# A change to a kernel

A Trainium2 kernel in raw Bass. Each change is traced through the code before it is run; then its result is given, and at the end why.

## The inputs

From the reference program:

~~~python
D_MODEL = 1024
BATCH = 1
SEQ = 512
DEPTH = 1
CHUNK = 64
ROPE_THETA = 10000.0
RMS_EPS = 1e-6
NEG_INF = -1e30
A_HEADS = 8
A_HEAD_DIM = 64
A_WIDTH = A_HEADS * A_HEAD_DIM
IDX_HEADS = 8
IDX_DIM = 64
IDX_ROPE_DIM = 32
TOPK_MAX = 256
SPARSE_Q_BLOCK = 32
B_HEADS = 8
B_NOPE_DIM = 64
B_ROPE_DIM = 32
B_QK_DIM = B_NOPE_DIM + B_ROPE_DIM
B_V_DIM = 64
B_WIDTH = B_HEADS * B_V_DIM
Q_LORA = 384
KV_LORA = 256
DENSE_Q_BLOCK = 128
D_MIX = A_WIDTH + B_WIDTH
IN_SPLITS = (A_WIDTH, A_WIDTH, A_WIDTH, A_WIDTH, IDX_HEADS * IDX_DIM, IDX_DIM, IDX_HEADS,
             Q_LORA, KV_LORA, B_ROPE_DIM, B_WIDTH)
D_IN = 4 * A_WIDTH + IDX_HEADS * IDX_DIM + IDX_DIM + IDX_HEADS + Q_LORA + KV_LORA + B_ROPE_DIM + B_WIDTH
DEPTH_2 = 4
N_MIXERS = 3
BLOCK = 128
N_BUCKETS = 32
MAX_DISTANCE = 128
N_BIAS_CH = 16
DA_HEADS = 8
DA_QK_DIM = 64
DA_V_DIM = 2 * DA_QK_DIM
SB_HEADS = 16
SB_DIM = D_MODEL // SB_HEADS
SW_Q_HEADS = 16
SW_KV_HEADS = 4
SW_DIM = 64
SW_WINDOW = 128
D_FF = 2752
def setup_inputs(seed=0):
    out = dict(first_inputs(seed))
    for name, value in second_inputs(seed + 1).items():
        if name != "x":
            out[name + "_2"] = value
    return out
def setup_inputs(seed=0):
    import zlib
    import numpy as np
    out = dict(_drawn_inputs(seed))
    spreads = {}
    factors = {'norm_gain': 3.956,
     'a_q_norm': 8.0,
     'a_k_norm': 8.0,
     'b_q_latent_norm': 8.0,
     'b_kv_latent_norm': 8.0,
     'b_q_norm': 8.0,
     'b_k_norm': 8.0,
     'sw_sinks_2': 64.0,
     'rel_bias_2': 2.798,
     'attn_norm_2': 8.0,
     'ffn_norm_2': 8.0,
     'da_lambda_2': 8.0,
     'da_subln_2': 8.0,
     'sw_w_qkv_2': 5.435,
     'ffn_conv_b_2': 8.0}
    for name, (base, spread) in spreads.items():
        noise = np.random.default_rng([zlib.crc32(name.encode()), seed]).standard_normal(out[name].shape)
        drawn = base * np.exp(spread * noise) if base else spread * noise
        out[name] = __import__('jax').numpy.asarray(drawn.astype(out[name].dtype))
    for name, factor in factors.items():
        out[name] = (out[name] * factor).astype(out[name].dtype)
    return out
~~~

## The kernel

This version passes the check below. Parts that the changes do not touch are left out, as marked.

~~~python
from contextlib import ExitStack
from itertools import chain as joined
import math
import numpy as np
import concourse.bass as bass
from concourse import mybir
F32 = mybir.dt.float32
F32R = mybir.dt.float32r
ALU = mybir.AluOpType
ACT = mybir.ActivationFunctionType
AX = mybir.AxisListType
P = 128
S = 512
D = 1024
KT = D // P
TT = S // P
# ... lines 17 to 21 left out
A_HEADS, A_DIM = 8, 64
IDX_HEADS, IDX_DIM = 8, 64
B_HEADS, B_NOPE, B_ROPE = 8, 64, 32
B_QK = B_NOPE + B_ROPE
# ... lines 26 to 28 left out
LAST = F_TILES - 1
HALF = 64
DOWN_K = (8, 8, 6)
UP_PIECES = F_TILES
DOWN_PIECES = 4 * len(DOWN_K)
N_CH = 16
SLOTS = 3
TOEP = 640
# ... lines 37 to 42 left out
BAND = [(P * max(i - 1, 0), P * min(i + 1, 2)) for i in range(TT)]
# ... lines 44 to 47 left out
C_NORM0 = 0
# ... lines 49 to 52 left out
C_LATENT = C_SUBLN + 2
C_HEAD = C_LATENT + 5
# ... lines 55 to 68 left out
    def at(self, name, k):
        return self.base.get(name, 0) + k
    def after(self, **signals):
        return Stage({**self.base, **{k: self.base.get(k, 0) + v for k, v in signals.items()}}, self.totals)
    def slot(self, name, k, n):
        return (self.base.get(name, 0) + k) % n
PAIRS = 8
PAIRS_B = B_HEADS // 2
def pair_scores(p):
    if p < PAIRS_B:
        return [(j, i) for j in range(2) for i in range(TT)]
    return [(j, i) for i in range(TT) for j in range(2)]
# ... lines 81 to 97 stand in the diff
ROOTS = {"q_latent": (0, 0, TT), "q_b": (1, 0, 32), "kv_latent": (2, 32, TT), "k_b": (3, 32, 32),
         "k_a": (4, 0, 32), "q_a": (5, 32, 32)}
TILES = KT
# ... lines 101 to 112 left out
def plan_stages():
    def residual(parts, last=False):
# ... lines 115 to 119 left out
    def linear(pieces, units, **extra):
        return {"piece": pieces, "unit_ready": units, "unit_taken": units, **extra}
# ... lines 122 to 137 left out
    plan = [("first", {"xh_ready": KT, "xl_ready": KT, "sq_ready": KT, "sq_added": KT - 1}),
            ("norm_in", norm),
            ("index_q", linear(3, 8, **rtok)),
            ("latents_q", linear(1, 2)),
            ("expand_q", linear(2, UQ_UNITS)),
# ... lines 143 to 149 stand in the diff
                      "pv_done": PAIRS, "o_taken": PAIRS, "oh_ready": PAIRS, "ol_ready": PAIRS}),
            ("w_out", residual(1))]
    for l in range(N_LAYERS):
        plan.append((f"norm_a{l}", norm))
        plan.append((f"mix{l}", mix(MIXER[l])))
# ... lines 155 to 161 left out
    stages, at = {}, {}
# ... lines 163 to 167 left out
def piece_ends(stages):
    ends = []
    for name, b in stages.items():
        for j in range(b.totals.get("piece", 0)):
            if name.startswith("mix"):
                ends.append(("pu_ready", b.at("pu_ready", 2 * j + 2)))
            elif name.startswith("down"):
                g, c = divmod(j, len(DOWN_K))
                last = c == len(DOWN_K) - 1
                ends.append(("unit_ready", b.at("unit_ready", 2 * g + 2)) if last else
                            ("part_used", b.at("part_used", g * (len(DOWN_K) - 1) + c + 1)))
            elif name.startswith("expand"):
                ends.append(("unit_ready", b.at("unit_ready", 8 if name == "expand_kv" else 4 * j + 4)))
            elif name == "heads":
                ends.append(("unit_ready", b.at("unit_ready", 2 * j + 2)) if j % 2 else
# ... lines 183 to 188 stand in the diff
                ends.append(("unit_ready", b.at("unit_ready", 2 * j + 2)))
    return ends
def project_bank(m, unit):
    return m.turn[:, 512 * (unit - 2):512 * (unit - 1)] if unit in (2, 3) else m.ring[unit % 2][:]
def index_banks(m):
    return [m.turn[:, 0:512], m.turn[:, 512:1024], m.turn[:, 1024:1536], m.out[:]]
class Memory:
    def __init__(self, nc, ctx):
# ... lines 197 to 201 left out
        self.raw = [self.keep(f"raw{i}", [P, 2048]) for i in range(SLOTS)]
        self.whi = [self.keep(f"whi{i}", [P, 2048], F32R) for i in range(SLOTS)]
        self.wlo = [self.at(f"wlo{i}", [P, 2048], self.place[f"raw{i}"], F32R) for i in range(SLOTS)]
        self.cols = self.keep("cols", [P, N_COLS])
        self.ident = self.keep("ident", [P, P])
# ... lines 207 to 223 left out
        consts = base + 49152
# ... lines 225 to 227 left out
        self.relb = self.at("relb", [32, N_CH], consts + 3136)
        self.onehot = self.at("onehot", [32, TOEP], consts + 3264)
# ... lines 230 to 232 left out
        self.q_a = self.at("q_a", [P, TT, 4, P], o)
        self.k_a = self.at("k_a", [P, TT, 4, P], o + 8192)
        self.v_a = self.at("v_a", [P, TT, 4, P], o + 16384)
        self.q_i = self.at("q_i", [P, TT, 4, P], o + 24576)
        self.gate = self.at("gate", [P, KT, S], o + 32768)
        self.k_b = self.at("k_b", [P, B_HEADS, TT, B_QK], o + 49152)
# ... lines 239 to 242 left out
        self.q_b = self.at("q_b", [P, B_HEADS, TT, B_QK], o + 71296)
        self.rows = self.at("rows", [P, N_ROWS], o + 83584)
# ... lines 245 to 254 left out
        self.ct_l = [self.at(f"ct_l{k}", [P, S], at[1], F32R) for k, at in enumerate(ct_at)]
        self.csq = [self.at(f"csq{k}", [P, S], at[2]) for k, at in enumerate(ct_at)]
        self.tmp_a = self.at("tmp_a", [P, 2048], o + 32768)
        self.sq_b = [self.at(f"sq_b{i}", [P, 32, B_QK], o + 12288 * i) for i in range(2)]
# ... lines 259 to 270 left out
        self.qp = [self.at(f"qp{i}", [P, S], o + 63104 + 4096 * i) for i in range(2)]
        self.kp = [self.at(f"kp{i}", [P, S], o + 65152 + 4096 * i) for i in range(2)]
# ... lines 273 to 303 left out
        self.sp = [self.at(f"sp{i}", [P, PACKED], o + 69632 + 5120 * i) for i in range(2)]
# ... lines 305 to 320 left out
        self.ring = [psum(f"ring{i}", 512) for i in range(4)]
# ... lines 322 to 330 left out
    def at(self, name, shape, offset, dt=F32):
        self.place[name] = offset
        return self.nc.alloc_sbuf_tensor_at(name, shape, dt, offset=offset)
# ... lines 334 to 340 left out
def three_passes(pe, out, w_hi, w_lo, x_hi, x_lo, first, last, weights_stationary=True):
    passes = [(w_hi, x_hi), (w_hi, x_lo), (w_lo, x_hi)]
    if not weights_stationary:
        passes = [(x_hi, w_hi), (x_hi, w_lo), (x_lo, w_hi)]
    for n, (stationary, moving) in enumerate(passes):
        ins = pe.matmul(out, stationary, moving, start=first and n == 0, stop=last and n == 2)
    return ins
def tensor_program(pe, m, st, plan):
    def wait_piece(b, k):
        pe.wait_ge(m["lo_done"], b.at("piece", k))
    def wait_unit_free(b, k):
        if b.at("unit_taken", k) >= 4:
            pe.wait_ge(m["unit_taken"], b.at("unit_taken", k) - 3)
    def feature_group(slot, half, k, x, out):
        w = slice(k * 256 + half * P, k * 256 + (half + 1) * P)
        return three_passes(pe, out, m.whi[slot][:, w], m.wlo[slot][:, w], *x, k == 0, k == KT - 1)
    def first_piece(b, nb, signal):
        wait_piece(b, 0)
        slot = b.slot("piece", 0, SLOTS)
        out = [m.ring[b.slot("unit_ready", half, 4)][:] for half in range(2)]
        for half in range(2):
# ... lines 362 to 368 left out
        for half in range(2):
            feature_group(slot, half, KT - 1, X[KT - 1], out[half]).then_inc(m[signal], 1)
# ... lines 371 to 373 left out
    def feature_piece(b, j, xs):
        wait_piece(b, j)
        slot = b.slot("piece", j, SLOTS)
        for half in range(2):
            wait_unit_free(b, 2 * j + half)
            out = m.ring[b.slot("unit_ready", 2 * j + half, 4)][:]
            for k in range(KT):
                ins = feature_group(slot, half, k, xs[k], out)
            ins.then_inc(m["unit_ready"], 1)
    def token_group(slot, t, k, out):
        w = slice(k * 256, (k + 1) * 256)
        tok = slice(t * P, (t + 1) * P)
# ... lines 386 to 389 left out
        slot = b.slot("piece", j, SLOTS)
        for half in range(2):
# ... lines 392 to 397 left out
    X = [(m.xh[:, k, :], m.xl[:, k, :]) for k in range(KT)]
# ... lines 399 to 402 left out
        for lo, n in ((0, 512), (512, TOEP - 512)):
            ins = pe.matmul(m.turn[0:N_CH, lo:lo + n], m.relb[:], m.onehot[:, lo:lo + n], start=True, stop=True)
        ins.then_inc(m["diag_made"], 1)
    def turn_r(b):
        pe.wait_ge(m["r_ready"], b.at("r_ready", 0))
        for t in range(TT):
            ins = pe.transpose(m.out[:, t * P:(t + 1) * P], m.r[:, t * P:(t + 1) * P], m.ident[:])
        ins.then_inc(m["r_turned"], 1)
# ... lines 411 to 424 stand in the diff
        turn_r(b)
        token_half(b, 1, 3, 1)
        pe.wait_ge(m["unit_taken"], b.at("unit_taken", 2))
        for t in range(TT):
            ins = pe.transpose(m.ring[0][:, MISC * t:MISC * (t + 1)], m.misc_f[0:MISC, t * P:(t + 1) * P],
# ... lines 430 to 441 left out
    def index_turn(n):
        bank = index_bank(n)
        for t in range(TT):
            src = m.kdup[:, t, :] if n == 0 else m.q_i[:, t, n - 1, :]
            ins = pe.transpose(bank[:, t * P:(t + 1) * P], src, m.ident[:])
        ins.then_inc(m["ix_ready"], 1)
    def latent_sums(out, tiles):
        for t in range(TT):
            for k in tiles:
                ins = pe.matmul(out[:, t:t + 1], m.csq[k][:, t * P:(t + 1) * P], m.ones[:, 0:1],
                                start=k == tiles[0], stop=k == tiles[-1])
# ... lines 453 to 472 stand in the diff
            slot, c = b.slot("piece", j, SLOTS), j % 2
            for t in range(TT):
                unit, tok = 2 * (j - c) + t, slice(t * P, (t + 1) * P)
# ... lines 476 to 490 left out
    def index_pair(k):
        f, i = k // (TT - 1), 1 + k % (TT - 1)
        pe.wait_ge(m["ix_taken"], f + 2)
        for j in range(2):
            part = slice(64 * j, 64 * j + 64)
            pe.matmul(index_bank(INDEX_TURNS + 2 * k + j)[:, 0:CAUSAL_W[i]], m.qip[f][part, i * P:(i + 1) * P],
                      m.kip[part, 0:CAUSAL_W[i]], start=True, stop=True).then_inc(m["ix_ready"], 1)
    def expand_q(b):
# ... lines 499 to 502 left out
        pe.wait_ge(m["ct_hi"], 6)
        pe.wait_ge(m["unit_taken"], b.at("unit_taken", 0))
        sums = latent_sums(m.ring[b.slot("unit_ready", 3, 4)][:, 384:388], (2, 3, 4))
        for n in range(UQ_UNITS):
# ... lines 507 to 509 left out
            expand_unit(b, n, j, t, 0, 384, 384, [(2, 4), (0, 2), (1, 3)], sums)
            for k in some_after(TURNS_AFTER, n, ahead):
                index_turn(k)
# ... lines 513 to 525 stand in the diff
            wait_unit_free(b, UNITS[key])
# ... lines 527 to 542 stand in the diff
                else:
                    half = slice(64 * j, 64 * j + 64)
                    q, k = m.qp[0][half, :], m.kp[0][half, :]
# ... lines 546 to 552 left out
        def pv(p):
# ... lines 554 to 556 left out
            for kk in range(TT):
                at = TURN_BASE[kk]
                for j in range(2):
                    c = 64 * (2 * (p % PAIRS_B) + j)
# ... lines 561 to 574 stand in the diff
            if s >= 2:
                pv(s - 2)
            if 1 <= s < PAIRS + 1:
# ... lines 578 to 608 left out
    def residual(b, xs_of, parts, first=0):
        split = "ol_ready" if len(parts) == 1 else "hl_ready"
        tiles = sum(parts)
        for g in range(first, 4):
            for c, nk in enumerate(parts):
# ... lines 614 to 616 left out
                for half in range(2):
# ... lines 618 to 620 left out
                    for k in range(nk):
                        w = slice(k * 256 + half * P, k * 256 + (half + 1) * P)
                        kk = sum(parts[:c]) + k
                        if g == 0 and half == 0:
                            pe.wait_ge(m[split], b.at(split, kk + 1 - tiles))
# ... lines 626 to 682 left out
    def score_pair(b, t, i, qs, ks, lo, n):
        for j in range(2):
# ... lines 685 to 689 left out
            part = slice(64 * j, 64 * j + 64)
# ... lines 691 to 693 left out
        for at, to in places:
# ... lines 695 to 782 left out
    def mix_window(b, nb, ob):
# ... lines 784 to 801 left out
        for t in range(TILES + 2):
            if t < TILES:
                work.fill_to(starts[t])
                pe.wait_ge(m["pu_taken"], b.at("pu_taken", WINDOW_Q_UNIT[t] + 1))
                for i in range(TT):
                    lo, n = BAND[i]
# ... lines 808 to 825 left out
        slot, unit = b.slot("piece", LAST, SLOTS), 2 * LAST
# ... lines 827 to 832 left out
    for name in plan:
        b = st[name]
        if name == "first":
            pe.wait_ge(m["set_up"], 1)
# ... lines 837 to 844 stand in the diff
            heads(b)
        elif name.startswith("latents"):
            feature_piece(b, 0, X)
        elif name == "expand_q":
# ... lines 849 to 864 left out
def pool_program(pool, m, b, n_pieces):
# ... lines 866 to 870 left out
    for p in range(1, n_pieces):
# ... lines 872 to 874 left out
        slot = p % SLOTS
        pool.wait_ge(m["hi_done"], p)
        for q in range(4):
            part = slice(512 * q, 512 * q + 512)
            ins = pool.tensor_tensor(m.wlo[slot][:, part], m.raw[slot][:, part], m.whi[slot][:, part].bitcast(F32),
                                     ALU.subtract)
# ... lines 881 to 897 stand in the diff
    sp.dma_start(rearranged(m.lam_in, "p a b c -> p (a b c)"),
                 bass.AP(tensor=rows2.tensor, offset=N_CH, ap=[[0, P], [1, 512]])).then_inc(m["consts"], 16)
    sp.dma_start(m.trig_a[:], d["trig_a"]).then_inc(m["consts"], 16)
    sp.dma_start(m.trig_b[:], d["trig_b"]).then_inc(m["consts"], 16)
    sp.dma_start(m.chunk[:], d["chunk"]).then_inc(m["consts"], 16)
    for p in range(SLOTS, len(ends)):
        signal, count = ends[p - SLOTS]
# ... lines 905 to 911 stand in the diff
        if p >= n_pieces:
            return
        act.wait_ge(m[f"raw{p % SLOTS}"], 16 * (p // SLOTS + (p % SLOTS > 0)))
        act.activation(m.whi[p % SLOTS][:], m.raw[p % SLOTS][:], ACT.Copy).then_inc(m["hi_done"], 1)
    def split_x(b, k, gain):
        act.activation(m.xh[:, k, :], m.h[:, k, :], ACT.Copy,
                       scale=m.cols[:, gain + k:gain + k + 1]).then_inc(m["xh_ready"], 1)
    def square(b, k):
        if k >= 3:
            act.wait_ge(m["sq_added"], b.at("sq_added", k - 2))
        dst = m.var[:] if k == 0 else m.sq[:, k % 2, :]
        act.activation(dst, m.h[:, k, :], ACT.Square).then_inc(m["sq_ready"], 1)
# ... lines 924 to 939 stand in the diff
    def norm(b):
        act.wait_ge(m["var_ready"], b.at("var_ready", 1))
# ... lines 942 to 945 left out
        n, at, groups = ROOTS[name]
# ... lines 947 to 955 left out
    def spread_diagonals():
        act.wait_ge(m["row_stored"], 32)
        for name, n in (("diag", TOEP), ("band", 384)):
            src = bass.AP(tensor=d[f"{name}_row"].tensor, offset=0, ap=[[n, N_CH], [0, P], [1, n]])
            act.dma_start(d[f"{name}_store"], src).then_inc(m["bias_stored"], 16)
    def latent_tile(b, u, k):
        gain = m.cols[:, C_LATENT + k:C_LATENT + k + 1]
        act.wait_ge(m["unit_ready"], b.at("unit_ready", u + 1))
        unit = m.ring[b.slot("unit_ready", u, 4)]
        act.activation(m.ct_h[k][:], unit[:], ACT.Copy, scale=gain).then_inc(m["ct_hi"], 1)
        act.activation(m.csq[k][:], unit[:], ACT.Square).then_inc(m["ct_hi"], 1)
    def latents_q(b):
        act.wait_ge(m["unit_taken"], b.at("unit_taken", 0))
        latent_tile(b, 0, 2)
        split_hi(b, 2)
        latent_tile(b, 1, 3)
    def latents_kv(b):
# ... lines 973 to 978 stand in the diff
        act.wait_ge(m["unit_ready"], b.at("unit_ready", u + 1))
        for t in range(2 * (u % 2), 2 * (u % 2) + 2):
            unit = m.ring[b.slot("unit_ready", u, 4)][:, 256 * (t % 2):256 * (t % 2) + 256]
            ins = act.activation(dst[:, t, lo:lo + 256], unit, ACT.Copy, scale=m.rtok[:, t:t + 1])
# ... lines 983 to 990 left out
        for u, unit in enumerate((2, 3, 6, 7)):
# ... lines 992 to 995 left out
    def index_relu(k):
        i = 1 + k % (TT - 1)
        for j in range(2):
            n = INDEX_TURNS + 2 * k + j
            act.wait_ge(m["ix_ready"], n + 1)
            if k >= TT - 1:
                act.wait_ge(m["acced"], 2 * (k - (TT - 1)) + j + 1)
            act.activation(m.relu[j][i - 1][:], index_banks(m)[n % 4][:, 0:CAUSAL_W[i]],
                           ACT.Relu).then_inc(m["ix_taken"], 1)
    def expand_q(b):
# ... lines 1006 to 1008 left out
        for n in range(UQ_UNITS):
            j, t = divmod(n, TT)
            act.wait_ge(m["unit_ready"], b.at("unit_ready", n + 1))
            act.activation(m.q_b[:, 4 * j:4 * j + 4, t, :],
                           m.ring[b.slot("unit_ready", n, 4)][:, 0:384].rearrange("p (h c) -> p h c", c=B_QK),
                           ACT.Copy, scale=m.latent_scale[:, 1, t:t + 1]).then_inc(m["unit_taken"], 1)
            for k in some_after(PAIRS_AFTER, n):
                index_relu(k)
            if n == 2:
# ... lines 1018 to 1026 stand in the diff
        act.wait_ge(m["unit_taken"], b.at("unit_taken", 0))
        for n in range(KV_UNITS):
            t, half = divmod(n, 2)
# ... lines 1030 to 1033 left out
            act.activation(m.v_b[:, t, 256 * half:256 * half + 256].rearrange("p (h c) -> p h c", c=64),
                           unit[:, :, B_NOPE:128], ACT.Copy, scale=scale).then_inc(m["unit_taken"], 1)
            if n == 3:
                split_hi(b, 2)
        act.wait_ge(m["unit_taken"], b.at("unit_taken", KV_UNITS))
        act.wait_ge(m["kr_ready"], 1)
        square_heads(m.sq_b[0], m.k_b)
    def square_heads(dst, x):
        act.activation(dst[:], rearranged(x, "p h t c -> p (h t) c"), ACT.Square).then_inc(m["squared"], 1)
    def silu(b, unit, u):
        gate = m.gate[:, (u + 4) % 8, :]
        act.wait_ge(m["unit_taken"], b.at("unit_taken", unit + 1))
        act.activation(gate, gate, ACT.Silu).then_inc(m["gate_ready"], 1)
    def gates(b):
        act.preload_act_table_set("silu_and_others")
# ... lines 1049 to 1055 stand in the diff
            act.wait_ge(m["unit_ready"], b.at("unit_ready", u + 1))
            act.activation(x[:, t], m.ring[b.slot("unit_ready", u, 4)][:].rearrange("p (f c) -> p f c", c=P), ACT.Copy,
                           scale=m.rtok[:, t:t + 1]).then_inc(m["unit_taken"], 1)
        def squares(x):
            act.wait_ge(m["unit_taken"], b.at("unit_taken", 4 if x is m.k_a else 8))
            if x is m.q_a:
                act.wait_ge(m["ssv_ready"], ROOTS["k_a"][0] + 1)
# ... lines 1063 to 1088 left out
    def attn(b):
        def exps(p):
            for j, i in pair_scores(p):
                act.wait_ge(m["unit_taken"], b.at("unit_taken", UNITS[("score", p, j, i)] + 1))
# ... lines 1093 to 1095 left out
        def take_turned(p, j):
# ... lines 1097 to 1099 left out
            act.activation(m.at_1[j][:], m.turn[:, 0:PACKED], ACT.Copy).then_inc(m["at_ready"], 1)
        def out_high(p):
            act.wait_ge(m["o_taken"], b.at("o_taken", p + 1))
            act.activation(m.o1h[(p + 4) % 8][:], m.ot[p % 2][:], ACT.Copy).then_inc(m["oh_ready"], 1)
# ... lines 1104 to 1117 left out
    def load_bias(h):
        src = bass.AP(tensor=d["diag_store"].tensor, offset=2 * h * P * TOEP + P - 1,
                      ap=[[TOEP - 1, P], [P * TOEP, 2], [1, S]])
        act.dma_start(m.toep[h % 2][:], src).then_inc(m[f"toep{h % 2}"], 16)
# ... lines 1122 to 1131 left out
    def mix_diff(b, layer):
# ... lines 1133 to 1137 left out
        for t in range(TILES + 2):
            hi_at(b, "diff", t, 0)
            if 1 <= t < TILES + 1:
# ... lines 1141 to 1143 left out
                act.activation(m.aT[(t - 1) % 2][:], m.turn[:, 0:PACKED], ACT.Copy).then_inc(m["at_ready"], 1)
# ... lines 1145 to 1170 left out
    def mix_stick(b):
        act.dma_start(m.strict[:], d["strict"]).then_inc(m["strict_landed"], 16)
        split_hi(b, 2)
        def softplus(h):
            t, j = divmod(h, 2)
            sp = m.sp[j][:]
# ... lines 1177 to 1188 left out
        def weights(h):
# ... lines 1190 to 1209 left out
    def mix_window(b):
        for q in range(4):
            src = bass.AP(tensor=d["band_store"].tensor, offset=4 * q * P * 384 + P - 1,
# ... lines 1213 to 1216 left out
        def weights(h):
# ... lines 1218 to 1236 left out
    def residual(b, parts, gain, mixer=False):
# ... lines 1238 to 1248 left out
    def up(b):
        act.preload_act_table_set("silu_and_others")
        for t in range(UP_PIECES):
            split_hi(b, t + 2)
            act.wait_ge(m["conv_cols"], b.at("conv_cols", t + 1))
            cols, taps = m.conv[t % 2], m.taps[t % 2]
            rows = HALF if t == LAST else P
            for g in range(1 if t == LAST else 2):
                act.wait_ge(m["unit_taken"], b.at("unit_taken", 2 * t + (2 if t == LAST else g + 1)))
                act.activation(taps[g][:], m.u[g][:], ACT.Identity, scale=cols[:, 4 * g + 2:4 * g + 3],
                               bias=cols[:, 4 * g + 3:4 * g + 4]).then_inc(m["tap2"], 1)
            act.wait_ge(m["tap0"], b.at("tap0", 2 * t + 1))
            act.activation(taps[0][0:rows, :], taps[0][0:rows, :], ACT.Silu).then_inc(m["silu"], 1)
# ... lines 1262 to 1270 left out
        elif name in FIRST:
# ... lines 1272 to 1287 left out
def vector_program(dve, m, st, plan):
# ... lines 1289 to 1299 left out
    def split_lo(b, k, gain):
        dve.wait_ge(m["xh_ready"], b.at("xh_ready", k + 1))
        dve.scalar_tensor_tensor(m.xl[:, k, :], m.h[:, k, :], m.cols[:, gain + k:gain + k + 1],
                                 m.xh[:, k, :].bitcast(F32), ALU.mult, ALU.subtract).then_inc(m["xl_ready"], 1)
    def add_square(b, k):
        dve.wait_ge(m["sq_ready"], b.at("sq_ready", k + 1))
        if k == 0:
            return
        if k >= 2:
            dve.wait_ge(m["sq_added"], b.at("sq_added", k - 1))
        dve.tensor_tensor(m.var[:], m.var[:], m.sq[:, k % 2, :], ALU.add).then_inc(m["sq_added"], 1)
    def ring(b, k):
        return m.ring[b.slot("unit_ready", k, 4)]
    def wait_unit(b, k):
# ... lines 1314 to 1326 stand in the diff
        chain(dve.tensor_tensor(m.lam_prod[:], m.lam_in[:, :, 0:4:2, :], m.lam_in[:, :, 1:4:2, :], ALU.mult))
        dve.tensor_reduce(m.lam_sum[:], rearranged(m.lam_prod, "p a b c -> p (a b) c"), AX.X,
                          ALU.add).then_inc(m["lam_sum"], 1)
# ... lines 1330 to 1337 left out
        for slot, layer in enumerate(l for l in range(N_LAYERS) if MIXER[l] == "diff"):
# ... lines 1339 to 1366 left out
    def newton(name):
        n, at, groups = ROOTS[name]
        part = slice(at, at + groups)
# ... lines 1370 to 1374 left out
    def head_sums(name, squared, sq, width):
        n, at, groups = ROOTS[name]
        part = slice(at, at + groups)
# ... lines 1378 to 1390 left out
    def gain_tables(tables, trig, half, gains):
        w = 2 * half
        for table, at in zip(tables, gains):
            row = lambda lo, n: m.rows[:, at + lo:at + lo + n].unsqueeze(1).broadcast_to([P, TT, n])
            own.done(dve.tensor_tensor(table[:, :, 0:w], trig[:, :, 0:w], row(0, w), ALU.mult))
            own.done(dve.tensor_tensor(table[:, :, w:w + half], trig[:, :, w:w + half], row(half, half), ALU.mult))
# ... lines 1397 to 1403 stand in the diff
        latent_low(b, 0, 4)
        wait_unit(b, 1)
        dve.tensor_copy(m.misc_f[0:MISC, :], m.ring[1][0:MISC, :]).then_inc(m["unit_taken"], 1)
# ... lines 1407 to 1429 left out
    def latents_q(b):
        latent_low(b, 0, 2)
        latent_low(b, 1, 3)
        for n in range(INDEX_TURNS):
            dve.wait_ge(m["ix_ready"], n + 1)
            dst = m.kip if n == 0 else m.qip[n - 1]
            dve.tensor_copy(dst[:], index_banks(m)[n % 4]).then_inc(m["ix_taken"], 1)
    def latent_scale(name, summed, sums, x, width):
        at = ROOTS[name][1]
# ... lines 1439 to 1444 left out
    def index():
        n = 0
        for k in range(INDEX_PAIRS):
            f, i = k // (TT - 1), 1 + k % (TT - 1)
            for j in range(2):
                h = 2 * f + j
                dve.wait_ge(m["ix_taken"], INDEX_TURNS + n + 1)
                src, w = m.relu[j][i - 1][:], m.wsc[:, i, h:h + 1]
                if h == 0:
                    ins = dve.tensor_scalar(m.acc[i][:], src, w, None, ALU.mult)
                else:
                    dve.wait_ge(m["acced"], n if j else n - 2 * (TT - 1) + 2)
                    ins = dve.scalar_tensor_tensor(m.acc[i][:], src, w, m.acc[i][:], ALU.mult, ALU.add)
                ins.then_inc(m["acced"], 1)
                n += 1
        dve.wait_ge(m["acced"], n)
        for i in range(1, TT):
            diag = m.acc[i][:, P * i:P * i + P]
            own.done(dve.tensor_tensor(diag, diag, m.chunk[:, 3 * P:S], ALU.subtract))
        own.settle()
# ... lines 1465 to 1472 left out
    def expand_q(b):
        sums = ring(b, 3)[:, 384:388]
# ... lines 1475 to 1481 left out
    def expand_kv(b):
# ... lines 1483 to 1490 left out
        dve.tensor_copy(m.c1[:], m.wsc[:, :, 0]).then_inc(m["qkb_ready"], 1)
# ... lines 1492 to 1501 left out
    def take_gate(b, unit, u):
        wait_unit(b, unit)
# ... lines 1504 to 1512 stand in the diff
        for i in range(1, TT):
            own.done(dve.max(m.w8[:, i - 1, :], left[i - 1]))
        own.settle()
        for i in range(1, TT):
            own.done(dve.match_replace(m.mask[:, BLOCK_OFF[i]:BLOCK_OFF[i] + CAUSAL_W[i]], m.w8[:, i - 1, :],
                                       left[i - 1], PICKED))
    def make_mask():
        own.settle()
        own.done(dve.tensor_copy(m.mask[:, 0:P], m.chunk[:, 3 * P:S]))
        own.done(dve.tensor_scalar(m.mask[:, P:PACKED], m.mask[:, P:PACKED], PICKED / 2, BIG, ALU.is_gt, ALU.mult))
        own.settle()
    def attn(b):
        def scores(p):
            for j, i in pair_scores(p):
                if p >= 2:
                    dve.wait_ge(m["turned"], b.at("turned", 2 * p - 2 if p >= PAIRS_B else 2 * (p - 2) + j + 1))
# ... lines 1529 to 1534 left out
        def take_reciprocal(p, j):
            last = max(n for n, u in enumerate(pair_scores(p)) if u[0] == j)
            dve.wait_ge(m["exped"], b.at("exped", 8 * p + last + 1))
            dve.reciprocal(m.rl[:, p % 2, j, :], m.lsum[:, p % 2, j, :]).then_inc(m["rl_ready"], 1)
        def normalise(p):
            dve.wait_ge(m["rl_ready"], b.at("rl_ready", 2 * p + 1))
            for i in range(TT):
                row = m.e_1[p % 2][0][:, BLOCK_OFF[i]:BLOCK_OFF[i] + CAUSAL_W[i]]
# ... lines 1543 to 1559 stand in the diff
        def low(p):
            f = (p + 4) % 8
# ... lines 1562 to 1583 stand in the diff
            if 2 <= s < PAIRS + 2:
                gate(s - 2)
    def take_v(b, unit, v, half):
# ... lines 1587 to 1605 left out
    def mix_diff(b, layer):
        slot = MIXER[:layer].count("diff")
# ... lines 1608 to 1612 left out
        for t in range(TILES + 2):
# ... lines 1614 to 1633 left out
            if 2 <= t:
                h = t - 2
                dve.wait_ge(m["oh_ready"], b.at("oh_ready", h + 1))
                dve.scalar_tensor_tensor(m.ol[:, h, :], m.od[h % 3][:], scale, m.oh[:, h, :].bitcast(F32), ALU.mult,
                                         ALU.subtract).then_inc(m["ol_ready"], 1)
# ... lines 1639 to 1665 left out
    def take_low(b, t):
        dve.wait_ge(m["oh_ready"], b.at("oh_ready", t + 1))
        dve.tensor_tensor(m.ol[:, t, :], m.out[:], m.oh[:, t, :].bitcast(F32), ALU.subtract).then_inc(m["ol_ready"], 1)
    def mix_stick(b):
# ... lines 1670 to 1672 left out
        def sums(h):
            z, sp = m.z[h % 4], m.sp[h % 2]
# ... lines 1675 to 1706 left out
    def mix_window(b):
        def take(unit):
# ... lines 1709 to 1716 left out
            else:
                dve.wait_ge(m["pu_ready"], b.at("pu_ready", unit + 1))
                for g in range(2):
                    src = slice(64 * g, 64 * g + 64)
# ... lines 1721 to 1740 left out
        for unit in range(3):
# ... lines 1742 to 1773 left out
                dve.tensor_tensor(m.h[:, k, :], ring(b, k)[:], m.h[:, k, :], ALU.add).then_inc(m["unit_taken"], 1)
# ... lines 1775 to 1778 left out
    def conv_tap(b, n, g, y, shift, tap):
        cols = m.conv[n // 2 % 2]
        signal, before = (("tap1", "tap2"), ("tap0", "tap1"))[shift - 1]
# ... lines 1782 to 1784 left out
    def up(b, layer):
        for t in range(UP_PIECES):
            cols, taps = m.conv[t % 2], m.taps[t % 2]
# ... lines 1788 to 1795 left out
                dve.tensor_tensor(m.u[g][:], ring(b, 2 * t + g)[:], m.r[:], ALU.mult).then_inc(m["unit_taken"], 1)
# ... lines 1797 to 1812 left out
        dve.tensor_tensor(m.u[0][:], ring(b, n)[:], m.r[:], ALU.mult).then_inc(m["unit_taken"], 2)
# ... lines 1814 to 1840 left out
        elif name in FIRST:
# ... lines 1842 to 1859 left out
def build(nc, d, out, stop=None):
    stages, ends = plan_stages()
# ... lines 1862 to 1868 left out
    d["diag_store"] = nc.dram_tensor("diag_store", [N_CH, P, TOEP], F32).ap()
    d["band_store"] = nc.dram_tensor("band_store", [N_CH, P, 384], F32).ap()
# ... lines 1871 to 1897 left out
def piece(w):
# ... lines 1899 to 1921 left out
def weight_pieces(x):
    w = x["w_in"][0]
    q_a, k_a, v_a, g_a, q_i, k_i, w_i, c_q, c_kv, k_r, g_b = np.split(
# ... lines 1925 to 1927 left out
    for part in (rest, q_i, c_q[:, :256]):
# ... lines 1929 to 1932 left out
    for part in (k_a, q_a, v_a):
        out += [piece(part[:512]), piece(part[512:])]
    for part in (g_b, g_a):
        out += column_pieces(part)
    out += column_pieces(np.concatenate([x["w_out"][0][512:], x["w_out"][0][:512]]))
    for l in range(N_LAYERS):
# ... lines 1939 to 1946 left out
        for c in range(0, D, 256):
            k = 0
            for nk in DOWN_K:
                rows = np.zeros((nk * P, 256), w.dtype)
# ... lines 1951 to 1957 left out
def column_vectors(x):
    tiles = lambda v: v.reshape(-1, P).T
    parts = [tiles(x["norm_gain"][0])]
# ... lines 1961 to 1976 left out
    return np.concatenate(parts, axis=1)
def rope_table(dims, theta=10000.0):
    half = dims // 2
# ... lines 1980 to 1994 left out
    before = (i[None] < i[:, None]).astype(np.float32)
# ... lines 1996 to 2016 left out
~~~

## The check

Each version is built for the chip and then run in the instruction-level simulator with its race detector on. The run must end, and the outputs must be finite and agree with the reference within bounds. A version can fail by a data race, a semaphore race, a deadlock, NaN or inf, wrong values, a read of memory that it has not written, or a refusal by the build. The simulator fills memory that was never written with NaN and refuses most reads of bytes that still belong to an earlier tile.

## Change 1, to the kernel above

~~~diff
--- before.py
+++ after.py
@@ -81,17 +81,23 @@
 def pair_preps(p):
     return [(x, j) for j in range(2 if p < PAIRS_B else 1) for x in ("q", "k")]
 def pair_units():
-    order = [("prep", 0, *u) for u in pair_preps(0)] + [("gate", 6), ("gate", 7)]
+    order = [("gate", 6), ("gate", 7)]
     for p in range(PAIRS):
         order += [("score", p, *u) for u in pair_scores(p)]
         if p + 1 < PAIRS:
             order += [("prep", p + 1, *u) for u in pair_preps(p + 1)]
     return {u: n for n, u in enumerate(order)}
 UNITS = pair_units()
+GATES = [("gate", 0)]
+for u in range(1, 6):
+    GATES += [("gate", u)] + [("prep", 0, *x) for x in pair_preps(0)[u - 1:u]]
+GATE_UNITS = {u: n for n, u in enumerate(GATES)}
 INDEX_TURNS, INDEX_PAIRS = 5, 4 * (TT - 1)
 KV_UNITS, UQ_UNITS = 8, 8
 TURNS_AFTER = (1, 0, 0, 0, 0, 0, 0, 0)
 PAIRS_AFTER = (0, 1, 2, 2, 2, 2, 2, 1)
+FIRST_PARTS = ((0, 1), (1, 2), (2, 4), (4, 6), (6, 8))
+SQUARED_AFTER = ((), (), (0, 1), (2, 3), (), (4, 5, 6, 7))
 def some_after(table, unit, first=0):
     done = first + sum(table[:unit])
     return range(done, done + table[unit])
@@ -143,7 +149,7 @@
             ("latents_kv", linear(1, 2)),
             ("expand_kv", linear(1, KV_UNITS)),
             ("heads", linear(6, 12, half_used=3)),
-            ("gates", linear(3, 6)),
+            ("gates", linear(3, len(GATES))),
             ("attn", {"piece": 1, "unit_ready": len(UNITS), "unit_taken": len(UNITS), "gate_ready": 8,
                       "exped": 8 * PAIRS, "rl_ready": 2 * PAIRS,
                       "normed": TT * PAIRS, "normed_1": TT * PAIRS, "turned": 2 * PAIRS, "at_ready": 2 * PAIRS,
@@ -183,6 +189,8 @@
                             ("half_used", b.at("half_used", j // 2 + 1)))
             elif name == "index_q":
                 ends.append(("unit_ready", b.at("unit_ready", (2, 4, 8)[j])))
+            elif name == "gates":
+                ends.append(("unit_ready", b.at("unit_ready", GATE_UNITS[("gate", 2 * j + 1)] + 1)))
             elif name == "attn":
                 ends.append(("unit_ready", b.at("unit_ready", UNITS[("gate", 7)] + 1)))
             else:
@@ -411,14 +419,14 @@
     def index_q(b):
         out = [m.ring[half][:] for half in range(2)]
         for k in range(KT):
-            pe.wait_ge(m["first_lo"], k // 2 + 1)
+            pe.wait_ge(m["first_lo"], [lo <= k < hi for lo, hi in FIRST_PARTS].index(True) + 1)
             pe.wait_ge(m["xl_ready"], k + 1)
             for half in range(2):
                 ins = feature_group(0, half, k, X[k], out[half])
                 if k == KT - 1:
                     ins.then_inc(m["unit_ready"], 1)
         square_sum(st["norm_in"])
-        pe.wait_ge(m["consts"], N_CONSTS)
+        pe.wait_ge(m["hot_landed"], 3 * 16)
         bias_diagonals(b)
         wait_piece(b, 1)
         token_half(b, 1, 2, 0)
@@ -453,20 +461,23 @@
                 if (t, k) == (TT - 1, tiles[-1]):
                     ins.then_inc(m["latent_summed"], 1)
                 yield
-    def expand_unit(b, n, j, t, lo, cols, width, tiles, sums):
-        wait_unit_free(b, n)
+    def expand_unit(b, n, j, t, lo, cols, width, tiles, sums=iter(()), first=True, last=True):
+        if first:
+            wait_unit_free(b, n)
         slot, tok = b.slot("piece", j, SLOTS), slice(t * P, (t + 1) * P)
         out = m.ring[b.slot("unit_ready", n, 4)][:, 0:cols]
         for i, (k, tile) in enumerate(tiles):
             w = slice(k * width + lo, k * width + lo + cols)
             passes = [(m.ct_h[tile], m.whi), (m.ct_h[tile], m.wlo), (m.ct_l[tile], m.whi)]
             for x, weights in passes:
-                ins = pe.matmul(out, x[:, tok], weights[slot][:, w], start=i == 0 and weights is m.whi and x is passes[0][0],
-                                stop=i == len(tiles) - 1 and x is m.ct_l[tile])
-                if not (i == len(tiles) - 1 and x is m.ct_l[tile]):
+                begins = first and i == 0 and weights is m.whi and x is passes[0][0]
+                ends = last and i == len(tiles) - 1 and x is m.ct_l[tile]
+                ins = pe.matmul(out, x[:, tok], weights[slot][:, w], start=begins, stop=ends)
+                if not ends:
                     next(sums, None)
                     next(sums, None)
-        ins.then_inc(m["unit_ready"], 1)
+        if last:
+            ins.then_inc(m["unit_ready"], 1)
     def heads(b):
         for j in range(6):
             wait_piece(b, j)
@@ -513,13 +524,45 @@
             for k in some_after(PAIRS_AFTER, n):
                 index_pair(k)
     def expand_kv(b):
+        def unit(n, tiles, **parts):
+            expand_unit(b, n, 0, n // 2, 512 * (n % 2), 512, 1024, tiles, **parts)
         wait_piece(b, 0)
+        pe.wait_ge(m["ct_hi"], 8)
+        pe.wait_ge(m["unit_taken"], b.at("unit_taken", -1))
+        for n in range(2):
+            unit(n, [(0, 0)], last=False)
         pe.wait_ge(m["ct_hi"], 10)
         pe.wait_ge(m["unit_taken"], b.at("unit_taken", 0))
         pe.wait_ge(m["ix_taken"], INDEX_TURNS + 2 * INDEX_PAIRS)
         sums = latent_sums(m.out, (0, 1))
-        for n in range(KV_UNITS):
-            expand_unit(b, n, 0, n // 2, 512 * (n % 2), 512, 1024, [(0, 0), (1, 1)], sums)
+        for n in range(2):
+            unit(n, [(1, 1)], sums=sums, first=False)
+        for n in range(2, KV_UNITS):
+            unit(n, [(0, 0), (1, 1)], sums=sums)
+    def turn_heads(out, p, x, j):
+        rows = B_QK if p < PAIRS_B else P
+        for t in range(TT):
+            if p < PAIRS_B:
+                src = (m.q_b if x == "q" else m.k_b)[:, 2 * p + j, t, :]
+            else:
+                src = (m.q_a if x == "q" else m.k_a)[:, t, p - PAIRS_B, :]
+            ins = pe.transpose(out[0:rows, t * P:(t + 1) * P], src, m.ident[:])
+        ins.then_inc(m["unit_ready"], 1)
+    def gate(b, unit, j, half):
+        if half == 0:
+            wait_piece(b, j)
+        wait_unit_free(b, unit)
+        for k in range(KT):
+            ins = feature_group(b.slot("piece", j, SLOTS), half, k, X[k], m.ring[b.slot("unit_ready", unit, 4)][:])
+        ins.then_inc(m["unit_ready"], 1)
+    def gates(b):
+        for n, unit in enumerate(GATES):
+            if unit[0] == "gate":
+                gate(b, n, *divmod(unit[1], 2))
+            else:
+                pe.wait_ge(m["qkb_ready"], 1)
+                wait_unit_free(b, n)
+                turn_heads(m.ring[b.slot("unit_ready", n, 4)], *unit[1:])
     def attn(b, ob):
         work = Work(first_out(ob, b))
         def bank(key):
@@ -527,16 +570,10 @@
             return m.ring[b.slot("unit_ready", UNITS[key], 4)]
         def prep(p):
             for x, j in pair_preps(p):
-                rows, out = (B_QK if p < PAIRS_B else P), bank(("prep", p, x, j))
-                for t in range(TT):
-                    if p < PAIRS_B:
-                        src = (m.q_b if x == "q" else m.k_b)[:, 2 * p + j, t, :]
-                    else:
-                        src = (m.q_a if x == "q" else m.k_a)[:, t, p - PAIRS_B, :]
-                    ins = pe.transpose(out[0:rows, t * P:(t + 1) * P], src, m.ident[:])
-                ins.then_inc(m["unit_ready"], 1)
+                turn_heads(bank(("prep", p, x, j)), p, x, j)
         def scores(p):
-            pe.wait_ge(m["unit_taken"], b.at("unit_taken", UNITS[("prep", p, *pair_preps(p)[-1])] + 1))
+            taken = UNITS[("prep", p, *pair_preps(p)[-1])] + 1 if p else 0
+            pe.wait_ge(m["unit_taken"], b.at("unit_taken", taken))
             for j, i in pair_scores(p):
                 if p < PAIRS_B:
                     q, k = m.qp[j][0:B_QK, :], m.kp[j][0:B_QK, :]
@@ -561,14 +598,8 @@
                     ins = pe.matmul(m.out[64 * j:64 * j + 64, kk * P:S], v[:, kk, c:c + 64],
                                     m.at_1[j][:, at:at + S - kk * P], start=kk == 0, stop=kk == TT - 1)
             ins.then_inc(m["pv_done"], 1)
-        pe.wait_ge(m["qkb_ready"], 1)
-        prep(0)
-        wait_piece(b, 0)
         for half in range(2):
-            out = bank(("gate", 6 + half))
-            for k in range(KT):
-                ins = feature_group(b.slot("piece", 0, SLOTS), half, k, X[k], out[:])
-            ins.then_inc(m["unit_ready"], 1)
+            gate(b, UNITS[("gate", 6 + half)], 0, half)
         for s in range(PAIRS + 2):
             if s < PAIRS:
                 scores(s)
@@ -837,8 +868,7 @@
         elif name == "norm_last":
             square_sum(b)
         elif name == "gates":
-            for j in range(3):
-                feature_piece(b, j, X)
+            gates(b)
         elif name == "index_q":
             index_q(b)
         elif name == "heads":
@@ -881,17 +911,17 @@
         ins.then_inc(m["lo_done"], 1)
 def sync_program(sp, m, d, ends, finish):
     sp.dma_start(m.cols[:, 0:KT], d["cols"][:, 0:KT]).then_inc(m["gain_landed"], 16)
-    for q in range(4):
-        sp.dma_start(m.h[:, 2 * q:2 * q + 2, :], d["x"][:, 2 * q:2 * q + 2, :]).then_inc(m[f"x_landed{q}"], 16)
-        sp.dma_start(m.raw[0][:, 512 * q:512 * q + 512],
-                     d["pieces"][0][:, 512 * q:512 * q + 512]).then_inc(m[f"first_landed{q}"], 16)
+    for q, (lo, hi) in enumerate(FIRST_PARTS):
+        sp.dma_start(m.h[:, lo:hi, :], d["x"][:, lo:hi, :]).then_inc(m[f"x_landed{q}"], 16)
+        sp.dma_start(m.raw[0][:, 256 * lo:256 * hi],
+                     d["pieces"][0][:, 256 * lo:256 * hi]).then_inc(m[f"first_landed{q}"], 16)
     for slot in range(1, SLOTS):
         sp.dma_start(m.raw[slot][:], d["pieces"][slot]).then_inc(m[f"raw{slot}"], 16)
     sp.dma_start(m.cols[:, KT:N_COLS], d["cols"][:, KT:N_COLS]).then_inc(m["cols_landed"], 16)
     spread = lambda t, n: bass.AP(tensor=t.tensor, offset=0, ap=[[0, P], [1, n]])
-    sp.dma_start(m.ident[:], d["ident"]).then_inc(m["consts"], 16)
-    sp.dma_start(m.onehot[:], d["onehot"]).then_inc(m["consts"], 16)
-    sp.dma_start(m.relb[:], d["relb"]).then_inc(m["consts"], 16)
+    sp.dma_start(m.ident[:], d["ident"]).then_inc(m["hot_landed"], 16)
+    sp.dma_start(m.onehot[:], d["onehot"]).then_inc(m["hot_landed"], 16)
+    sp.dma_start(m.relb[:], d["relb"]).then_inc(m["hot_landed"], 16)
     sp.dma_start(m.rows[:], spread(d["rows"], N_ROWS)).then_inc(m["consts"], 16)
     rows2 = d["rows2"]
     sp.dma_start(m.sinks[:], bass.AP(tensor=rows2.tensor, offset=0, ap=[[0, P], [1, N_CH]])).then_inc(m["consts"], 16)
@@ -905,7 +935,7 @@
         sp.wait_ge(m[signal], count)
         sp.dma_start(m.raw[p % SLOTS][:], d["pieces"][p]).then_inc(m[f"raw{p % SLOTS}"], 16)
     finish(sp)
-N_CONSTS = 9 * 16
+N_CONSTS = 6 * 16
 def scalar_program(act, m, d, st, plan, n_pieces):
     def split_hi(b, j):
         p = b.at("piece", j)
@@ -924,16 +954,18 @@
     def first(b):
         act.preload_act_table_set("natural_log_exp_and_others")
         act.wait_ge(m["gain_landed"], 16)
-        for k in range(KT):
-            if k % 2 == 0:
-                q = k // 2
-                part = slice(512 * q, 512 * q + 512)
-                act.wait_ge(m[f"first_landed{q}"], 16)
-                act.activation(m.whi[0][:, part], m.raw[0][:, part], ACT.Copy).then_inc(m["first_hi"], 1)
-                act.wait_ge(m[f"x_landed{q}"], 16)
-            split_x(b, k, C_NORM0)
+        for q, (lo, hi) in enumerate(FIRST_PARTS):
+            part = slice(256 * lo, 256 * hi)
+            act.wait_ge(m[f"first_landed{q}"], 16)
+            act.activation(m.whi[0][:, part], m.raw[0][:, part], ACT.Copy).then_inc(m["first_hi"], 1)
+            act.wait_ge(m[f"x_landed{q}"], 16)
+            for k in range(lo, hi):
+                split_x(b, k, C_NORM0)
+            for k in SQUARED_AFTER[q]:
+                square(b, k)
+        split_hi(b, 1)
+        for k in SQUARED_AFTER[-1]:
             square(b, k)
-        split_hi(b, 1)
         act.wait_ge(m["cols_landed"], 16)
         act.wait_ge(m["lam_sum"], 1)
         act.activation(m.lam_sum[:], m.lam_sum[:], ACT.Exp).then_inc(m["lam_exp"], 1)
@@ -973,6 +1005,9 @@
         split_hi(b, 2)
         latent_tile(b, 0, 0)
         latent_tile(b, 1, 1)
+        act.wait_ge(m["unit_taken"], b.at("unit_taken", 0))
+        act.wait_ge(m["acced"], 2 * INDEX_PAIRS)
+        square_heads(m.sq_b[1], m.q_b)
         small_rsqrt("q_b")
         small_rsqrt("kv_latent")
     def take_tokens(b, u, dst, lo):
@@ -1018,9 +1053,6 @@
                 split_hi(b, 2)
             if n == 6:
                 split_hi(b, 3)
-        act.wait_ge(m["unit_taken"], b.at("unit_taken", UQ_UNITS))
-        act.wait_ge(m["acced"], 2 * INDEX_PAIRS)
-        square_heads(m.sq_b[1], m.q_b)
     def expand_kv(b):
         act.wait_ge(m["latent_scaled"], 2)
         act.wait_ge(m["row_stored"], 32)
@@ -1049,7 +1081,7 @@
         for u in range(6):
             if u % 2 == 0:
                 split_hi(b, 2 + u // 2)
-            silu(b, u, u)
+            silu(b, GATE_UNITS[("gate", u)], u)
     def heads(b):
         def take(u):
             x, t = (m.k_a, m.q_a, m.v_a)[u // 4], u % 4
@@ -1314,13 +1346,16 @@
         dve.wait_ge(m["unit_ready"], b.at("unit_ready", k + 1))
     def first(b):
         dve.memset(m.ones[:], 1.0).then_inc(m["set_up"], 1)
-        for k in range(KT):
-            if k % 2 == 0:
-                part = slice(256 * k, 256 * k + 512)
-                dve.wait_ge(m["first_hi"], k // 2 + 1)
-                dve.tensor_tensor(m.wlo[0][:, part], m.raw[0][:, part], m.whi[0][:, part].bitcast(F32),
-                                  ALU.subtract).then_inc(m["first_lo"], 1)
-            split_lo(b, k, C_NORM0)
+        for q, (lo, hi) in enumerate(FIRST_PARTS):
+            part = slice(256 * lo, 256 * hi)
+            dve.wait_ge(m["first_hi"], q + 1)
+            dve.tensor_tensor(m.wlo[0][:, part], m.raw[0][:, part], m.whi[0][:, part].bitcast(F32),
+                              ALU.subtract).then_inc(m["first_lo"], 1)
+            for k in range(lo, hi):
+                split_lo(b, k, C_NORM0)
+            for k in SQUARED_AFTER[q]:
+                add_square(b, k)
+        for k in SQUARED_AFTER[-1]:
             add_square(b, k)
         dve.wait_ge(m["consts"], N_CONSTS)
         dve.tensor_scalar(m.neg_sinks[:], m.sinks[:], -1.0, None, ALU.mult).then_inc(m["set_up"], 1)
@@ -1397,7 +1432,7 @@
             own.done(dve.tensor_tensor(table[:, :, w + half:2 * w], trig[:, :, w:w + half], row(0, half), ALU.mult))
         own.settle()
     def latent_low(b, u, k):
-        dve.wait_ge(m["ct_hi"], {4: 2, 2: 4, 3: 6, 0: 8, 1: 10}[k])
+        dve.wait_ge(m["ct_hi"], {4: 2, 2: 4, 3: 6, 0: 7, 1: 9}[k])
         dve.scalar_tensor_tensor(m.ct_l[k][:], ring(b, u)[:], m.cols[:, C_LATENT + k:C_LATENT + k + 1],
                                  m.ct_h[k][:].bitcast(F32), ALU.mult, ALU.subtract).then_inc(m["unit_taken"], 1)
     def index_q(b):
@@ -1504,9 +1539,23 @@
         dve.tensor_tensor(m.gate[:, (u + 4) % 8, :], ring(b, unit)[:], m.r[:], ALU.mult).then_inc(m["unit_taken"], 1)
     def gates(b):
         dve.wait_ge(m["unit_taken"], b.at("unit_taken", 0))
-        for u in range(6):
-            take_gate(b, u, u)
-            pick_round(8 + u)
+        for n, unit in enumerate(GATES):
+            if unit[0] == "gate":
+                take_gate(b, n, unit[1])
+            else:
+                take_heads(b, n, *unit[1:])
+            if n + 1 == len(GATES) or GATES[n + 1][0] == "gate":
+                pick_round(8 + unit[1] if unit[0] == "gate" else 8 + GATES[n - 1][1])
+    def take_heads(b, unit, p, x, j):
+        dst = (m.qp if x == "q" else m.kp)[j]
+        wait_unit(b, unit)
+        if p < PAIRS_B:
+            gain = m.cols[0:B_QK, C_HEAD + (x == "k"):C_HEAD + (x == "k") + 1]
+            ins = dve.tensor_scalar(dst[0:B_QK, :], ring(b, unit)[0:B_QK, :], gain,
+                                    -(B_QK ** -0.5) if x == "q" else 1.0, ALU.mult, ALU.mult)
+        else:
+            ins = dve.tensor_scalar(dst[:], ring(b, unit)[:], -(A_DIM ** -0.5) if x == "q" else 1.0, None, ALU.mult)
+        ins.then_inc(m["unit_taken"], 1)
     def pick_round(t):
         left = [m.acc[i][:] if t == 0 else m.mask[:, BLOCK_OFF[i]:BLOCK_OFF[i] + CAUSAL_W[i]] for i in range(1, TT)]
         own.settle()
@@ -1543,17 +1592,7 @@
                 dve.tensor_scalar(row, row, m.rl[:, p % 2, 0, i:i + 1], None, ALU.mult).then_inc(m["normed"], 1)
         def take_prep(p):
             for x, j in pair_preps(p):
-                k = UNITS[("prep", p, x, j)]
-                dst = (m.qp if x == "q" else m.kp)[j]
-                wait_unit(b, k)
-                if p < PAIRS_B:
-                    gain = m.cols[0:B_QK, C_HEAD + (x == "k"):C_HEAD + (x == "k") + 1]
-                    ins = dve.tensor_scalar(dst[0:B_QK, :], ring(b, k)[0:B_QK, :], gain,
-                                            -(B_QK ** -0.5) if x == "q" else 1.0, ALU.mult, ALU.mult)
-                else:
-                    ins = dve.tensor_scalar(dst[:], ring(b, k)[:], -(A_DIM ** -0.5) if x == "q" else 1.0, None,
-                                            ALU.mult)
-                ins.then_inc(m["unit_taken"], 1)
+                take_heads(b, UNITS[("prep", p, x, j)], p, x, j)
         def gate(p):
             dve.wait_ge(m["pv_done"], b.at("pv_done", p + 1))
             dve.tensor_tensor(m.ot[p % 2][:], m.out[:], m.gate[:, (p + 4) % 8, :], ALU.mult).then_inc(m["o_taken"], 1)
@@ -1562,22 +1601,23 @@
             dve.wait_ge(m["oh_ready"], b.at("oh_ready", p + 1))
             dve.tensor_tensor(m.o1l[f][:], m.ot[p % 2][:], m.o1h[f][:].bitcast(F32),
                               ALU.subtract).then_inc(m["ol_ready"], 1)
-        take_prep(0)
         pick_round(14)
         take_gate(b, UNITS[("gate", 6)], 6)
         pick_round(15)
         take_gate(b, UNITS[("gate", 7)], 7)
-        make_mask()
         dve.wait_ge(m["gate_ready"], 8)
         for s in range(PAIRS + 3):
             if s < PAIRS:
                 scores(s)
             if s >= 3:
                 low(s - 3)
+            if s == 0:
+                take_prep(1)
+                make_mask()
             if s < PAIRS:
                 take_reciprocal(s, 0)
                 normalise(s)
-            if s + 1 < PAIRS:
+            if 1 <= s < PAIRS - 1:
                 take_prep(s + 1)
             if s < PAIRS:
                 take_reciprocal(s, 1)
~~~

### Trace

1. Hunks in order.
- Unit tables: `prep 0` leaves `UNITS`; `GATES`, `FIRST_PARTS` and `SQUARED_AFTER` are new.
- Plan and `piece_ends`: gates now has `len(GATES)` units.
- `index_q` on PE: the `first_lo` index changes, and `hot_landed` replaces `consts`.
- `expand_unit`/`expand_kv`: units 0 and 1 start early with tile 0 only.
- PE gates/attn: the pair 0 transposes move into gates.
- Sync: five first parts; ident, onehot and relb signal `hot_landed`; `N_CONSTS` is 6*16.
- ACT `first`: squares are regrouped and `split_hi(b, 1)` comes earlier.
- ACT: the q_b squares move to `latents_kv`; `silu` units are renumbered.
- DVE: `first` is regrouped; `latent_low` waits become 7 and 9; `gates` gains `take_heads`; `take_prep(1)` and `make_mask` move.

2. First piece. The parts are (0,1),(1,2),(2,4),(4,6),(6,8). PE waits for `first_lo` 1,2,3,3,4,4,5,5 at k=0..7. Part q covers columns 256*lo to 256*hi, the weights of exactly those k. DVE's `first_hi` wait of q+1 matches ACT's one increment per part. The widths sum to 2048 columns, so raw, whi and wlo are fully written. `x_landed{q}` covers h[lo:hi] before `split_x`, and `split_lo` follows `xh_ready`.

3. Can the squares lock up? ACT squares 0,1 after q=2, then 2,3 after q=3, then 4..7 after `split_hi`. Square 3 needs `sq_added` 1, which is DVE's add 1 after its q=2 splits, needing only `sq_ready` 2. Square 4 needs 2, which is add 2 and also frees sq slot 0. Square 7 needs 5, which is add 5, whose inputs precede it. DVE's order 0,1 / 2,3 / 4..7 mirrors ACT. The new position of `split_hi(b, 1)` depends only on `raw1`, an unconditional DMA. No cycle appears.

4. Constants. Three DMAs go to `hot_landed`, wait 48. Those left on `consts` are rows, sinks, lam_in, trig_a, trig_b and chunk: six, wait 96. Both waits are full totals, so partial DMA increments cannot satisfy them. PE's printed constant reads are relb, onehot and ident, plus ones through `set_up`. DVE still waits for `consts` before sinks and lam_in. How the new semaphore names are created is in left-out lines of `Memory`; `m[...]` is also used with formatted names elsewhere.

5. Ring slots. `index_q` uses ring[0] and ring[1] at base 0. Then latents_q is at base 8, expand_q at 10, latents_kv at 18, expand_kv at 20, heads at 28, gates at 40 and attn at 50. Gates gains 4 units and attn loses 4, so w_out keeps its base.

6. Early expand_kv. Units 0 and 1 take slots 0 and 1; latents_kv occupies 2 and 3. Slot 1 earlier held expand_q unit 7 and the sums in columns 384:388. Could unit 1 overwrite sums not yet read? PE waits for `unit_taken` 19, the increment of `latent_low(b, 0, 0)`. That sits on DVE after expand_q's work, and the VectorE queue is strict FIFO. Units 6 and 7 count to 18, so they are released too. Tile 0 operands: ct_h[0] by `ct_hi` 8, ct_l[0] by `unit_taken` 19. The groups stay open in separate banks, and `first=False` gives start False, so has_written survives and tile 1 adds. The interleaved sums go to m.out, a third bank, after `ct_hi` 10 and the full `ix_taken` wait.

7. Are the kv sums complete? The generator yields 4*2=8 times. Unit 0's second part has two non-ending passes with two nexts each, 4; unit 1 gives 4 more. The eighth issues the matmul carrying `latent_summed`. Unit 2 in slot 2 comes after `ct_hi` 10, so ACT's square of that bank is over.

8. `latent_low` waits. Each `latent_tile` increments `ct_hi` for Copy, then for Square. The new 7 and 9 are the Copy of tiles 0 and 1, so ct_h is written before DVE reads it. But `Square` of ring slot 2 may now run on ACT while DVE reads the same bank; the old 8 and 10 excluded this. No bytes are written by either, so it is no classic race. The Trainium skill's PSUM page says two different engines on one bank and quadrant collide on silicon, reads against reads included. Whether the simulator's detector counts two reads is not shown. This stays open as a possible B. Release is sound: PE rewrites those banks only after `ct_hi` 10.

9. q_b squares. ACT waits for `unit_taken` 18 (its own expand_q increments) and `acced` 24. The latent tiles before it wait only for PE's `unit_ready`. If DVE already waits for `squared`, ACT still arrives. Whether sq_b[1] overlaps the ct tiles turns on `ct_at`, which is left out.

10. Gates sequence: g0,g1,q0,g2,k0,g3,q1,g4,k1,g5, ten units. Piece ends: g1→2, g3→6, g5→10, each after the last read of its slot. ACT's `silu` waits at 1,2,4,6,8,10 correspond to DVE's `take_gate`. Split of piece 4 at u=4 needs piece 1's end, count 6, which PE reaches without it. Pick rounds: 8 after g0, none after g1, 9 after q0, 10, 11, 12 after k1, 13 after g5. Rounds 14 and 15 follow in attn, so none is lost.

11. Pair 0 transposes. Sources q_b and k_b are guarded by `pe.wait_ge(m["qkb_ready"], 1)`, the same guard as before. Destinations qp/kp span o+63104 to o+71296, ending where q_b starts. Other tenants of that span during gates are in left-out lines. `take_heads` reads 96 rows of a bank whose 96 rows were written, from one PSUM operand into SBUF, which is legal.

12. Attn start. PE does gates 6 and 7 as units 0 and 1, then `scores(0)` waits for the base 50, meaning all ten gates units are taken, including k1. DVE takes 0, 1, then scores 0. `take_prep(1)` waits on prep 1's `unit_ready`, issued by PE after scores 0, so matmuls complete in program order before qp/kp change. PE's preps need scores taken, which DVE did first. For s=1..6, `take_prep(s + 1)` covers pairs 2..7; none is missed or doubled.

13. `make_mask` now follows `scores(0)`. Would pair 0 read an unfinished mask? The operand of `scores` is left out. Pairs below PAIRS_B are the dense B heads and the selection belongs to the A heads from pair 4, well after `make_mask`. Its leading `own.settle()` still closes round 15.

14. Weighing. The counts, slots, groups and semaphores all balance. The riskiest new access is DVE's read of the latent bank beside ACT's `Square`. Its data is closed by `ct_hi` 7/9, yet a strict bank-conflict check could refuse it as B. Behind it come the placements of qp/kp and sq_b[1], whose neighbours are in left-out lines. With no write in that overlap, a pass is the likelier forecast.

Verdict before the run: it passes the check (chance of passing: 64 in 100).

### Result

The version failed with a data race.

~~~text
PsumBankConflict: PSUM bank conflict (core 0): DVE READ(ring2) and the earlier Activation READ(ring2) both use PSUM bank 2, partitions 0-31, and nothing orders them: the earlier instruction is Activation instruction #84 and engine DVE is only synchronized with Activation instructions through #83.
Prior Instruction I-1990 : ACT Activation out=[dt.float32@csq0_113_set:[[512, 128], [1, 512]]] in=[dt.float32@ring2_set:[[512, 128], [1, 512]], 0, 1, 0] func=ActivationFunctionType.Square  update:S[ct_hi]++1
Current Instruction I-4719 : DVE TensorScalarPtr wait:S[ct_hi]>=7 out=[dt.float32r@ct_l0_108_set:[[512, 128], [1, 512]]] in=[dt.float32@ring2_set:[[512, 128], [1, 512]], dt.float32@cols_61_set+82:[[793, 128], [1, 1]], dt.float32@ct_h0_103_set:[[512, 128], [1, 512]]] op0=AluOpType.mult reverse0=False op1=AluOpType.subtract reverse1=False apply_transpose=False is_tensor_scalar_addr=False is_scalar_tensor_tensor=True is_tensor_tensor_scan=False negate_second_output=False  update:S[unit_taken]++1
~~~

## Trying a fix

Step 8 found this. `csq0` from ring2 is the Square of `latent_tile(b, 0, 0)`, I-1990, whose increment is the eighth; DVE's `latent_low`, I-4719, waits for 7. Tile 1 repeats the slip with 9. The repair counts both Squares: 8 and 10.

~~~diff
--- before.py
+++ after.py
@@ -1433,5 +1433,5 @@
         own.settle()
     def latent_low(b, u, k):
-        dve.wait_ge(m["ct_hi"], {4: 2, 2: 4, 3: 6, 0: 7, 1: 9}[k])
+        dve.wait_ge(m["ct_hi"], {4: 2, 2: 4, 3: 6, 0: 8, 1: 10}[k])
         dve.scalar_tensor_tensor(m.ct_l[k][:], ring(b, u)[:], m.cols[:, C_LATENT + k:C_LATENT + k + 1],
                                  m.ct_h[k][:].bitcast(F32), ALU.mult, ALU.subtract).then_inc(m["unit_taken"], 1)
~~~

Counts 8 and 10 are the Square increments of tiles 0 and 1, so ACT leaves each bank before DVE reads it. ACT issues both Squares without waiting for `latent_low`, so no cycle arises, and PE's early wait for 19 stays reachable. The risk left is a second fault hidden behind this one: the later q_b squares into `sq_b[1]`, or `qp`/`kp` written during gates, whose neighbours stand in left-out lines. Chance of passing: 85 in 100.

The patched version passed the check.

The pass confirms that counts 8 and 10 cure the conflict; the patched version was not run on a chip. They add no order beyond what the bank rule needs and give up only the overlap of `latent_low` with the Square of its own tile. The rest of the change stands, and the printed code shows no other place to mend. Tile 1's count, 10, was not tested alone.

## Why change 1 failed

By the Trainium skill's PSUM page, two different engines must not use one bank and quadrant at once, two reads included. Before the change, the waits for tiles 0 and 1 counted both of ACT's reads of the bank. A chip is exposed too: the page measured ScalarE reads with VectorE reads raising a collision, mostly with wrong data. This kernel was not run on one.

The trace in hindsight. Step 8 had the pair and the rule but left it open because "Whether the simulator's detector counts two reads is not shown". The run shows that it does. The waits kept for tiles 4, 2 and 3, which are 2, 4 and 6, all count the Square; that pattern showed what the new 7 and 9 drop.

Step 14's "The counts, slots, groups and semaphores all balance" was false for the waits of 7 and 9, which leave the Squares unordered. It then called a pass likelier "With no write in that overlap", which is no defence under the rule that step 8 had cited. The placements it ranked behind, of `qp`/`kp` and `sq_b[1]`, and the counts of steps 9 and 10 stand unchanged in the patched version, which passed.

To carry over. When a change lowers a semaphore wait, list every instruction that the old count covered and that nothing else now orders before the waiting instruction. Check each against the waiting instruction and against every later instruction, on that engine or on one that waits for it, that relied on the old count: for shared bytes that either one of the two writes and, where the two run on different engines, for the same PSUM bank and quadrant, even where both only read; two TensorE writes from different row tiles of one tiling mode need the bank and quadrant check too.
